# Second feed-forward norm: spreading the per-token inverse RMS through a transpose and a DRAM row instead of a PE replication, with the plain blocks around it reordered

A Trainium2 kernel in raw Bass, reviewed for correctness before it was run.

## The reference

~~~python
import math
import jax, jax.numpy as jnp
from jax import lax
import numpy as np
D_MODEL = 1024
BATCH = 1
SEQ = 512
DEPTH = 1
D_MIX = D_MODEL
MLSTM_WIDTH = D_MIX // 2
N_MLSTM_HEADS = 4
HEAD_DIM = MLSTM_WIDTH // N_MLSTM_HEADS
POOL_WIDTH = D_MIX - MLSTM_WIDTH
POOL_WINDOWS = (2, 4, 8, 16)
N_POOL_GROUPS = len(POOL_WINDOWS)
POOL_GROUP_DIM = POOL_WIDTH // N_POOL_GROUPS
CONV_WIDTH = 4
CHUNK = 64
D_FF = 2816
EPS = 1e-6
OFF_QK = 0
OFF_V = 2 * MLSTM_WIDTH
OFF_O = 3 * MLSTM_WIDTH
OFF_G = 4 * MLSTM_WIDTH
OFF_P = OFF_G + 2 * N_MLSTM_HEADS
D_IN_PROJ = OFF_P + POOL_WIDTH
kernel_name = "hymba_mlstm_pool_macaron"
def rmsnorm(x, g):
    xf = x.astype(jnp.float32)
    y = xf * lax.rsqrt(jnp.mean(xf * xf, axis=-1, keepdims=True) + EPS)
    return (y * g.astype(jnp.float32)).astype(x.dtype)
def swiglu(h, w_gate, w_up, w_down):
    return (jax.nn.silu(h @ w_gate) * (h @ w_up)) @ w_down
def causal_dwconv(u, w, b):
    k_w, c = w.shape
    y = lax.conv_general_dilated(
        u, w[:, None, :].astype(u.dtype), window_strides=(1,),
        padding=[(k_w - 1, 0)], dimension_numbers=('NWC', 'WIO', 'NWC'),
        feature_group_count=c)
    return y + b.astype(u.dtype)
def mlstm_chunkwise(q, k, v, i_pre, f_pre):
    bsz, s, nh, d = q.shape
    nc = s // CHUNK
    to_chunks = lambda t: t.reshape(bsz, nc, CHUNK, nh, d).transpose(0, 3, 1, 2, 4)
    gate_chunks = lambda t: t.reshape(bsz, nc, CHUNK, nh).transpose(0, 3, 1, 2)
    qc = to_chunks(q)
    kc = to_chunks(k) * (d ** -0.5)
    vc = to_chunks(v)
    ig = gate_chunks(i_pre)
    bcum = jnp.cumsum(jax.nn.log_sigmoid(gate_chunks(f_pre)), axis=-1)
    def step(carry, inp):
        c_st, n_st, m_st = carry
        k_c, v_c, b_c, i_c = inp
        g = b_c[..., -1]
        a = g[..., None] - b_c + i_c
        m_new = jnp.maximum(g + m_st, jnp.max(a, axis=-1))
        w = jnp.exp(a - m_new[..., None])
        decay = jnp.exp(g + m_st - m_new)
        c_new = decay[..., None, None] * c_st + jnp.einsum('bhlk,bhlv->bhkv', k_c * w[..., None], v_c)
        n_new = decay[..., None] * n_st + jnp.einsum('bhl,bhlk->bhk', w, k_c)
        return (c_new, n_new, m_new), (c_st, n_st, m_st)
    init = (jnp.zeros((bsz, nh, d, d), jnp.float32),
            jnp.zeros((bsz, nh, d), jnp.float32),
            jnp.zeros((bsz, nh), jnp.float32))
    xs = (jnp.moveaxis(kc, 2, 0), jnp.moveaxis(vc, 2, 0),
          jnp.moveaxis(bcum, 2, 0), jnp.moveaxis(ig, 2, 0))
    _, (c_prev, n_prev, m_prev) = lax.scan(step, init, xs)
    c_prev = jnp.moveaxis(c_prev, 0, 2)
    n_prev = jnp.moveaxis(n_prev, 0, 2)
    m_prev = jnp.moveaxis(m_prev, 0, 2)
    causal = jnp.tril(jnp.ones((CHUNK, CHUNK), dtype=bool))
    inter_log = bcum + m_prev[..., None]
    dlog = bcum[..., :, None] - bcum[..., None, :] + ig[..., None, :]
    dlog = jnp.where(causal, dlog, -jnp.inf)
    m_t = jnp.maximum(inter_log, jnp.max(dlog, axis=-1))
    dw = jnp.exp(dlog - m_t[..., None])
    inter_w = jnp.exp(inter_log - m_t)
    scores = jnp.einsum('bhcld,bhcsd->bhcls', qc, kc) * dw
    num = (jnp.einsum('bhcls,bhcsd->bhcld', scores, vc)
           + inter_w[..., None] * jnp.einsum('bhcld,bhcdv->bhclv', qc, c_prev))
    qn = jnp.sum(scores, axis=-1) + inter_w * jnp.einsum('bhcld,bhcd->bhcl', qc, n_prev)
    den = jnp.maximum(jnp.abs(qn), jnp.exp(-m_t))
    h = num / den[..., None]
    return h.transpose(0, 2, 3, 1, 4).reshape(bsz, s, nh * d)
def multiscale_pool(u, pool_w, pool_scale):
    bsz, s, _ = u.shape
    pos = jnp.arange(1, s + 1, dtype=jnp.int32)
    outs = []
    for gi, win in enumerate(POOL_WINDOWS):
        ug = u[..., gi * POOL_GROUP_DIM:(gi + 1) * POOL_GROUP_DIM].astype(jnp.float32)
        cs = jnp.cumsum(ug, axis=1)
        lag = jnp.pad(cs, ((0, 0), (win, 0), (0, 0)))[:, :s]
        count = jnp.minimum(pos, win).astype(jnp.float32)
        outs.append((cs - lag) / count[None, :, None] - ug)
    pooled = jnp.stack(outs, axis=2)
    mixed = jnp.einsum('bsgc,gcd->bsgd', pooled, pool_w.astype(jnp.float32))
    return mixed.reshape(bsz, s, POOL_WIDTH) * pool_scale.astype(jnp.float32)
def setup_inputs(seed: int = 0) -> dict:
    key = jax.random.key(seed)
    ks = jax.random.split(key, 24)
    nrm = lambda k, shape, scale: jax.random.normal(k, shape, jnp.float32) * scale
    gain = lambda k, shape: 1.0 + 0.1 * jax.random.normal(k, shape, jnp.float32)
    col_scale = jnp.ones((D_IN_PROJ,), jnp.float32).at[OFF_G:OFF_P].set(0.1)
    w_in = nrm(ks[5], (DEPTH, D_MODEL, D_IN_PROJ), D_MODEL ** -0.5) * col_scale
    b_i = nrm(ks[6], (DEPTH, N_MLSTM_HEADS), 0.1)
    b_f = jnp.linspace(3.0, 6.0, N_MLSTM_HEADS, dtype=jnp.float32)[None, :] + nrm(ks[7], (DEPTH, N_MLSTM_HEADS), 0.1)
    return {
        "x": nrm(ks[0], (BATCH, SEQ, D_MODEL), 1.0),
        "ffn1_norm": gain(ks[1], (DEPTH, D_MODEL)),
        "ffn1_w_gate": nrm(ks[2], (DEPTH, D_MODEL, D_FF), D_MODEL ** -0.5),
        "ffn1_w_up": nrm(ks[3], (DEPTH, D_MODEL, D_FF), D_MODEL ** -0.5),
        "ffn1_w_down": nrm(ks[4], (DEPTH, D_FF, D_MODEL), D_FF ** -0.5),
        "mix_norm": gain(ks[8], (DEPTH, D_MODEL)),
        "w_in": w_in,
        "b_gates": jnp.concatenate([b_i, b_f], axis=-1),
        "conv_w": nrm(ks[9], (DEPTH, CONV_WIDTH, 2 * MLSTM_WIDTH), CONV_WIDTH ** -0.5),
        "conv_b": nrm(ks[10], (DEPTH, 2 * MLSTM_WIDTH), 0.01),
        "mh_norm": gain(ks[11], (DEPTH, MLSTM_WIDTH)),
        "pool_w": nrm(ks[12], (DEPTH, N_POOL_GROUPS, POOL_GROUP_DIM, POOL_GROUP_DIM), POOL_GROUP_DIM ** -0.5),
        "pool_scale": gain(ks[13], (DEPTH, POOL_WIDTH)),
        "w_out": nrm(ks[14], (DEPTH, D_MIX, D_MODEL), D_MIX ** -0.5),
        "ffn2_norm": gain(ks[15], (DEPTH, D_MODEL)),
        "ffn2_w_gate": nrm(ks[16], (DEPTH, D_MODEL, D_FF), D_MODEL ** -0.5),
        "ffn2_w_up": nrm(ks[17], (DEPTH, D_MODEL, D_FF), D_MODEL ** -0.5),
        "ffn2_w_down": nrm(ks[18], (DEPTH, D_FF, D_MODEL), D_FF ** -0.5),
        "final_norm": gain(ks[19], (D_MODEL,)),
    }
def reference(x, ffn1_norm, ffn1_w_gate, ffn1_w_up, ffn1_w_down, mix_norm, w_in, b_gates,
              conv_w, conv_b, mh_norm, pool_w, pool_scale, w_out, ffn2_norm, ffn2_w_gate,
              ffn2_w_up, ffn2_w_down, final_norm):
    bsz, s, _ = x.shape
    for l in range(DEPTH):
        x = x + 0.5 * swiglu(rmsnorm(x, ffn1_norm[l]), ffn1_w_gate[l], ffn1_w_up[l], ffn1_w_down[l])
        h = rmsnorm(x, mix_norm[l])
        proj = h @ w_in[l]
        qk = jax.nn.silu(causal_dwconv(proj[..., OFF_QK:OFF_V], conv_w[l], conv_b[l]))
        q = qk[..., :MLSTM_WIDTH].astype(jnp.float32).reshape(bsz, s, N_MLSTM_HEADS, HEAD_DIM)
        k = qk[..., MLSTM_WIDTH:].astype(jnp.float32).reshape(bsz, s, N_MLSTM_HEADS, HEAD_DIM)
        v = proj[..., OFF_V:OFF_O].astype(jnp.float32).reshape(bsz, s, N_MLSTM_HEADS, HEAD_DIM)
        o_gate = jax.nn.sigmoid(proj[..., OFF_O:OFF_G].astype(jnp.float32))
        gates = proj[..., OFF_G:OFF_P].astype(jnp.float32) + b_gates[l].astype(jnp.float32)
        i_pre = gates[..., :N_MLSTM_HEADS]
        f_pre = gates[..., N_MLSTM_HEADS:]
        hm = mlstm_chunkwise(q, k, v, i_pre, f_pre).reshape(bsz, s, N_MLSTM_HEADS, HEAD_DIM)
        hm = hm * lax.rsqrt(jnp.mean(hm * hm, axis=-1, keepdims=True) + EPS)
        hm = o_gate * (hm.reshape(bsz, s, MLSTM_WIDTH) * mh_norm[l].astype(jnp.float32))
        hp = multiscale_pool(proj[..., OFF_P:], pool_w[l], pool_scale[l])
        mix = jnp.concatenate([hm, hp], axis=-1).astype(x.dtype) @ w_out[l]
        x = x + mix
        x = x + 0.5 * swiglu(rmsnorm(x, ffn2_norm[l]), ffn2_w_gate[l], ffn2_w_up[l], ffn2_w_down[l])
    return rmsnorm(x, final_norm)
_drawn_inputs = setup_inputs
def setup_inputs(seed=0):
    import zlib
    import numpy as np
    out = dict(_drawn_inputs(seed))
    spreads = {}
    factors = {'conv_b': 24.57}
    for name, (base, spread) in spreads.items():
        noise = np.random.default_rng([zlib.crc32(name.encode()), seed]).standard_normal(out[name].shape)
        drawn = base * np.exp(spread * noise) if base else spread * noise
        out[name] = __import__('jax').numpy.asarray(drawn.astype(out[name].dtype))
    for name, factor in factors.items():
        out[name] = (out[name] * factor).astype(out[name].dtype)
    return out
~~~

## The kernel before

This version passed the check below.

Parts that the change does not touch are left out, as marked.

~~~python
from contextlib import ExitStack
import numpy as np
import concourse.bass as bass
from concourse import mybir
F32 = mybir.dt.float32
F32R = mybir.dt.float32r
I32 = mybir.dt.int32
ALU = mybir.AluOpType
ACT = mybir.ActivationFunctionType
P = 128
T = 512
D = 1024
KD = D // P
FF = 2816
FB = FF // P
HEADS = 4
TB = T // P
EPS = 1e-6
ROOT_EPS = 1e-3
K_SCALE = float(P) ** -0.5
WINDOWS = (2, 4, 8, 16)
MAXWIN = 16
TINY = 1e-37
RSQRT_SEED = float(0x5F1FFFF9)
RSQRT_A, RSQRT_B = 0.703952253, 2.38924456
UNIT = 8 * P
SLOTS = 4
RAWS = 2
DN_UNITS = 3
PLAIN = (4, 2)
NSP = (FB - PLAIN[0], FB - PLAIN[1])
SB = (0, NSP[0])
UPP1 = 0
DN1 = UPP1 + 2 * PLAIN[0]
MIX = DN1 + DN_UNITS * KD
QK_UNIT = [MIX + i for i in (1, 2, 3, 4, 6, 7, 9, 10)]
V_UNIT = [MIX + i for i in (5, 8, 11, 12)]
O_UNIT = MIX + 13
PL_UNIT = O_UNIT + HEADS
WO_UNIT = PL_UNIT + HEADS
UPP2 = WO_UNIT + KD
DN2 = UPP2 + 2 * PLAIN[1]
N_UNITS = DN2 + DN_UNITS * KD
SUP = (N_UNITS, N_UNITS + 2 * NSP[0])
AFTER = (DN1, DN2)
N_ROWS = N_UNITS + 2 * (NSP[0] + NSP[1])
PLAIN_BANKS = ((0, 1), (2, 3), (4, 5), (6, 1))
HALF = T // 2
KH = KD // 2
PLACE = {1: 0, 5: 1, 6: 2, 2: 3, 7: 4, 4: 5, 3: 7}
T_OF = {7: 0, 6: 1, 4: 2}
STORES = ((0, 2), (2, 2), (4, 2), (6, 1), (7, 1))
LAST_STORES = ((0, 1), (1, 1), (2, 2), (4, 2), (6, 2))
FIRST_SQ = 1
WARMUPS = 4
SUMW = 64
STEPS = 10
LAST_STEPS = 4
IDLE = 4
FIRST_DVE = 5
HSTEPS = STEPS + 1
MEAN_AT = (4, 5, 4, 4, 4)
V_GAIN = 0
V_CONVW = V_GAIN + 4 * KD
V_CONVB = V_CONVW + 4 * KD
V_MH = V_CONVB + KD
V_PSC = V_MH + HEADS
V_BG = V_PSC + HEADS
V_MEAN_D = V_BG + 1
V_MEAN_H = V_MEAN_D + 1
V_INV = V_MEAN_H + 1
V_EPS = V_INV + HEADS * MAXWIN
N_VEC = V_EPS + 1
S_OFF = {0: 0, 1: 512, 3: 896, 2: 1024}
S_COLS = 1280
def build_layer(nc, weights, pool_w, x_t, vecs, consts, neg_rows, root_rows, norm_rows, out):
    ctx = ExitStack()
    with ctx:
        def sb(name, shape, dt=F32):
            return ctx.enter_context(nc.sbuf_tensor(name, shape, dt))
        def sem(name):
            return ctx.enter_context(nc.semaphore(name))
# ... lines 83 to 91 left out
        QK, VB, SC, PO, PW = 0, 8, 12, 15, 17
# ... lines 93 to 96 left out
        ones = sb("ones", [P, P])
        mask = sb("mask", [P, P])
        rcol = sb("rcol", [P, TB])
        ycol = sb("ycol", [P, TB])
# ... lines 101 to 108 left out
        with ExitStack() as ffn_only:
            xe_hi = ffn_only.enter_context(nc.sbuf_tensor("xe_hi", [P, 3, KH, HALF], F32R))
            xe_lo = ffn_only.enter_context(nc.sbuf_tensor("xe_lo", [P, 3, KH, HALF], F32R))
        with ExitStack() as start_only:
            first4 = start_only.enter_context(nc.sbuf_tensor("first4", [P, KD, T], F32))
# ... lines 114 to 116 left out
        root = sb("root", [P, 2, T])
        turned = sb("turned", [P, P])
        ps = ctx.enter_context(nc.psum_tensor("ps", [P, 8, T], F32))
        ccol, mcol = cols[:, 0:TB * HEADS], cols[:, TB * HEADS:]
# ... lines 121 to 132 left out
        XP = FB - KH
# ... lines 134 to 160 left out
        sq_made, ssq_made, ssq_zero = sem("sq_made"), sem("ssq_made"), sem("ssq_zero")
        ms_made, rep_made, rinv_made = sem("ms_made"), sem("rep_made"), sem("rinv_made")
        col_step = sem("col_step")
        gate_scaled, silu_made = sem("gate_scaled"), sem("silu_made")
# ... lines 165 to 187 left out
        half_made, qsq_made = sem("half_made"), sem("qsq_made")
        norm_turned, norm_out, norm_in = sem("norm_turned"), sem("norm_out"), sem("norm_in")
        turn_made, root_out, root_in = sem("turn_made"), sem("root_out"), [sem(f"root_in{i}") for i in range(2)]
        mix_hi_made, mix_made = sem("mix_hi_made"), sem("mix_made")
# ... lines 192 to 224 left out
        def _(sp):
# ... lines 226 to 231 left out
                sp.dma_start(first4[:, k], weights[k // 2, :, (k % 2) * T:(k % 2 + 1) * T]).then_inc(first_in[k], 16)
                if k > 0:
                    sp.dma_start(x[:, k], x_t[k * P:(k + 1) * P]).then_inc(x_in[k], 16)
            load(SLOTS, SLOTS)
            load(SLOTS + 1, SLOTS + 1)
            def load_block(p, s, j):
                n = SUP[p] + 2 * s + j // 2
                at = slice((j % 2) * T, (j % 2 + 1) * T)
                sp.dma_start(block_of(p, j), weights[bass.ds(n, 1), :, at].rearrange("a p n -> p (a n)")
                             ).then_inc(blk_in[j], 16)
            def strassen_blocks(p):
                q = AFTER[p]
                sp.wait_ge(lo_made, q - 1)
                load_block(p, 0, 0)
                load_block(p, 0, 1)
                sp.wait_ge(lo_made, q)
                load_block(p, 0, 2)
                load_block(p, 0, 3)
                with sp.Fori(1, NSP[p]) as s:
                    sp.wait_ge(s_made[3], s + SB[p])
                    load_block(p, s, 2)
                    sp.wait_ge(f_lo[1], s + SB[p])
                    load_block(p, s, 0)
                    sp.wait_ge(f_lo[4], s + SB[p])
                    load_block(p, s, 3)
                    sp.wait_ge(f_lo[2], s + SB[p])
                    load_block(p, s, 1)
                sp.wait_ge(f_lo[1], SB[p] + NSP[p])
                sp.wait_ge(f_lo[2], SB[p] + NSP[p])
                load(q, q)
                sp.wait_ge(s_made[3], SB[p] + NSP[p])
                sp.wait_ge(f_lo[4], SB[p] + NSP[p])
                load(q + 1, q + 1)
            def units(first, end):
                loops = (end - first) // RAWS
                with sp.Fori(0, loops) as it:
                    for j in range(RAWS):
                        sp.wait_ge(lo_made, it * RAWS + (first + j - RAWS + 1))
                        load(it * RAWS + (first + j), first + j)
                for n in range(first + loops * RAWS, end):
                    sp.wait_ge(lo_made, n - RAWS + 1)
                    load(n, n)
            def spread_norm(i):
                sp.wait_ge(norm_turned, i + 1)
                sp.dma_start(norm_rows[i].rearrange("(b p) -> b p", p=P), turned[0:TB]).then_inc(norm_out, 16)
                sp.wait_ge(norm_out, 16 * (i + 1))
                sp.dma_start(rinv[:], norm_rows[i:i + 1].partition_broadcast(P)).then_inc(norm_in, 16)
            units(SLOTS + RAWS, DN1)
            strassen_blocks(0)
            def spread_row(h):
                sp.dma_start(r_all[h % 2], neg_rows[h:h + 1].partition_broadcast(P)).then_inc(r_in[h % 2], 16)
            def unit(n):
                sp.wait_ge(lo_made, n - RAWS + 1)
                load(n, n)
            units(DN1 + RAWS, MIX + 6)
            spread_norm(0)
            units(MIX + 6, MIX + 15)
            sp.wait_ge(neg_made, 1)
            sp.dma_start(neg_rows, neg_m).then_inc(neg_out, 16)
            sp.wait_ge(neg_out, 16)
            spread_row(0)
            unit(MIX + 15)
            unit(MIX + 16)
# ... lines 295 to 302 left out
            def spread_root(h):
                sp.wait_ge(turn_made, h + 1)
                sp.dma_start(root_rows[h].rearrange("(b p) -> b p", p=P), turned[0:TB]).then_inc(root_out, 16)
                sp.wait_ge(root_out, 16 * (h + 1))
                if h >= 2:
# ... lines 308 to 331 left out
        def _(pe):
# ... lines 333 to 379 left out
            def mean_columns(stage):
                pe.wait_ge(ssq_made, KD * (stage + 1))
                for tb in range(TB):
                    mm = pe.matmul(ps_rep[:, tb:tb + 1], ssq[:, tb * P:(tb + 1) * P],
                                   scalar_of(V_MEAN_D), start=True, stop=True)
                mm.then_inc(ms_made, 1)
            def replicate(stage):
                pe.wait_ge(col_step, STEPS * (stage + 1))
                spread_columns(ps_rep, range(TB)).then_inc(rep_made, 1)
            def turn_norm(stage):
                pe.wait_ge(col_step, STEPS * (stage + 1))
                pe.transpose(ps[0:TB, 7, 0:P], ycol[:], ident[:]).then_inc(rep_made, 1)
            def ffn_up(base, p, stage, mean_at, rep_at):
                def plain(f):
                    def before(unit):
                        def hook(k):
                            if unit == 0:
                                pe.wait_ge(xg_made, KD * stage + k + 1)
                            if (unit, k) == mean_at:
                                mean_columns(stage)
                            if (unit, k) == rep_at:
                                replicate(stage)
                        return hook
                    if f <= 1 and base == 0:
                        if f == 0:
                            first_units()
                        return
                    for i in range(2):
                        n = base + 2 * f + i
                        if f == 3 and i == 1:
                            pe.wait_ge(prod_made, p * FB + 1)
                        column_block(n, n, ps[:, PLAIN_BANKS[f][i]], before(2 * f + i), plain=True, halves=n == SLOTS)
                def moving(i, k):
                    if i in T_OF:
                        return xe_hi[:, T_OF[i], k], xe_lo[:, T_OF[i], k]
                    k = k + KH if i in (2, 3) else k
                    at = slice(HALF, T) if i in (3, 5) else slice(0, HALF)
                    return xg_hi[:, k, at], xg_lo[:, k, at]
                def product(i, s, par, acc, first=False):
                    pe.wait_ge(f_lo[i], s + (SB[p] + 1))
# ... lines 420 to 434 left out
                def period(s, par, early=False, head=False):
                    if head:
                        pe.wait_ge(b11_made, 2 * (p + 1))
                        pe.wait_ge(te_made, 2 * KH * (p + 1))
                    if not early or PLAIN[p] == 4:
                        pe.wait_ge(prod_made, s + (p * FB + PLAIN[p] - 1))
                    product(1, s, par, ps_b[par], True)
                    if head and PLAIN[p] == 4:
                        pe.wait_ge(gate_scaled, p * FB + PLAIN[p])
                    if not early:
                        pe.wait_ge(c12_made, s + (SB[p] - 1))
                    product(5, s, par, ps_c[par], True)
                    if not head:
                        last_two(s - 1, 1 - par, (3,))
                    pe.wait_ge(p1_copied, s + (SB[p] + 1))
                    product(6, s, par, ps_b[par])
                    if not head:
                        last_two(s - 1, 1 - par, (4,))
                    if head:
                        pe.wait_ge(rinv_made, 1 + p)
                    else:
                        pe.wait_ge(c11_made, s + SB[p])
                    product(2, s, par, ps_a, True)
                    pe.wait_ge(u2_copied, s + (SB[p] + 1))
                    product(7, s, par, ps_b[par])
                for f in range(PLAIN[p]):
                    plain(f)
                period(0, 0, early=True, head=True)
                period(1, 1, early=True)
                with pe.Fori(1, NSP[p] // 2) as it:
                    period(it * 2, 0)
                    period(it * 2 + 1, 1)
                last_two(NSP[p] - 1, 1, (3, 4))
            def down_block(base, p, out_stage, d, j):
                acc = ps[:, 2 + j % 2]
                pe.wait_ge(ssq_made, d + (KD * (out_stage + 1) - 1))
                for f in range(FB):
                    n = base + DN_UNITS * j + f // KD
# ... lines 473 to 529 left out
            def mixer():
# ... lines 531 to 612 left out
                def mean_hook(k):
                    if k == 2:
                        mean_columns(1)
                    if k == KD - 1:
                        turn_norm(1)
                for n in range(MIX + 1, O_UNIT):
                    if n in QK_UNIT:
# ... lines 620 to 674 left out
                for ks in ((7, 6), (5,), (4,)):
                    for d in range(3):
                        if d > 0 or ks != (7, 6):
                            part(d, ks, last=ks == (4,))
                for d in range(3, KD):
                    n = WO_UNIT + d
                    if d >= 4:
                        pe.wait_ge(x_new, KD + d - 3)
                    column_block(n, n, ps[:, 4 + d % 4],
                                 m_hi=act_hi[:, QK:QK + KD], m_lo=act_lo[:, QK:QK + KD])
            pe.wait_ge(zeros_made, 1)
            for _ in range(WARMUPS):
                pe.matmul(ps_rep[:, 0:HALF], zeros[:, 0:P], zeros[:, 0:HALF], start=True, stop=True)
            pe.matmul(ps_rep[:, 0:P], zeros[:, 0:P], zeros[:, 0:P], start=True, stop=True)
            pe.wait_ge(vec_in, 16)
            ffn_up(UPP1, 0, 0, None, (4, 1))
            ffn_down(DN1, 0, 0, KD // 4)
            mixer()
            ffn_up(UPP2, 1, 2, (1, 2), (2, 0))
            ffn_down(DN2, 1, 2, KD // 4 - 1)
            last_blocks()
        @block.scalar
        def _(act):
            act.dma_start(vec[:], vecs).then_inc(vec_in, 16)
            act.preload_act_table_set("silu_and_others")
            def split_hi(k, seen, loads, first=False):
                act.wait_ge(raw_in[k % RAWS], loads * 16)
                if not first:
                    act.wait_ge(unit_used, seen - (SLOTS - 1))
                if k == MIX:
                    act.activation(gate_columns(w_hi[:, k % SLOTS], 0), gate_columns(raw[:, k % RAWS], 0), ACT.Copy
                                   ).then_inc(hi_made, 1)
                else:
                    act.activation(w_hi[:, k % SLOTS], raw[:, k % RAWS], ACT.Copy).then_inc(hi_made, 1)
            def prep_x(d, stage):
                if stage == 0:
                    act.wait_ge(x_in[d], 16)
                else:
                    act.wait_ge(x_new, KD * (stage - 1) + d + 1)
                if stage < 3:
                    hi = xg_hi[:, d] if stage == 1 else plain_x(d, 0)
                    act.activation(hi, x[:, d], ACT.Copy, scale=scalar_of(V_GAIN + stage * KD + d)
                                   ).then_inc(xhi_made, 1)
            def square_x(d, stage):
# ... lines 719 to 722 left out
            def terms_first(p, k):
                if k > 0:
                    act.wait_ge(t_step, 4 * (p * KH + k))
                act.activation(b1_sb, x[:, k], ACT.Copy, scale=scalar_of(V_GAIN + 2 * p * KD + k)).then_inc(b1_made, 1)
            def terms_hi(p, k):
                act.wait_ge(t_step, 4 * (p * KH + k) + 1)
                act.activation(xg_hi[:, k, HALF:T], tt[:, 0:HALF], ACT.Copy).then_inc(t_hi_made, 1)
                act.wait_ge(t_step, 4 * (p * KH + k) + 4)
                act.activation(xe_hi[:, :, k], tt[:, HALF:].rearrange("p (a n) -> p a n", n=HALF), ACT.Copy
                               ).then_inc(t_hi_made, 1)
            def own_block(p):
                act.wait_ge(xg_made, KD * 2 * p + KH)
                act.activation(xg_hi[:, 0:KH, 0:HALF], f32(act_hi[:, XP:FB, 0:HALF]), ACT.Copy).then_inc(b11_made, 1)
                act.activation(xg_lo[:, 0:KH, 0:HALF], f32(act_lo[:, XP:FB, 0:HALF]), ACT.Copy).then_inc(b11_made, 1)
            def ffn_up(base, p, stage):
                q = AFTER[p]
                def hi_of(i, s, par):
                    if i in (5, 6, 3, 7):
                        j = {5: 1, 6: 2, 7: 3, 3: 4}[i]
                        act.wait_ge(s_made[j], s + (SB[p] + 1))
                        src = s_sum[j]
                    else:
                        j = {1: 0, 2: 1, 4: 3}[i]
                        act.wait_ge(blk_in[j], s * 16 + 16 * (SB[p] + 1))
                        src = block_of(p, j)
                    act.activation(factor(i, par, p)[0], src, ACT.Copy).then_inc(f_hi[i], 1)
                def silu(f):
                    act.wait_ge(gate_scaled, f + (p * FB + 1))
                    act.activation(g_full, g_full, ACT.Silu).then_inc(silu_made, 1)
                def act_high(f):
                    act.wait_ge(prod_made, f + (p * FB + 1))
                    hi = act_hi[:, bass.ds(f, 1)].rearrange("p a n -> p (a n)")
                    act.activation(hi, u_full, ACT.Copy).then_inc(act_hi_made, 1)
                def split_after(j):
                    for i in ((1, 5), (6, 2), (7,), (3, 4))[j]:
# ... lines 758 to 761 left out
                    act.wait_ge(raw_in[n % RAWS], loads_of(n) * 16)
                    act.activation(w_hi[:, n % SLOTS], raw[:, n % RAWS], ACT.Copy).then_inc(hi_made, 1)
                def iteration(s, par, head=False, tail=False):
                    act.wait_ge(p_done[1], s + (SB[p] + 1))
                    act.activation(p1_sb[par], ps_b[par], ACT.Copy).then_inc(p1_copied, 1)
                    if head and p == 0:
                        act_high(PLAIN[p] - 1)
                    if not tail:
                        hi_of(1, s + 1, 1 - par)
                    act.wait_ge(p_done[5], s + (SB[p] + 1))
                    act.activation(p5_sb[par], ps_c[par], ACT.Copy).then_inc(p5_copied, 1)
                    if tail:
                        split_after(0)
                    else:
                        hi_of(5, s + 1, 1 - par)
                    if head:
                        act.wait_ge(unit_used, q)
                        hi_of(4, s + 1, 1 - par)
                    else:
                        act.wait_ge(p_done[3], s + SB[p])
                    hi_of(3, s, par)
                    act.wait_ge(p_done[6], s + (SB[p] + 1))
                    act.activation(u2_sb[par], ps_b[par], ACT.Copy).then_inc(u2_copied, 1)
                    if not tail:
                        hi_of(6, s + 1, 1 - par)
                    if not head:
                        silu(s + (PLAIN[p] - 1))
                    if not head and not tail:
                        act.wait_ge(p_done[4], s + SB[p])
                        hi_of(4, s + 1, 1 - par)
                    if not head:
                        act_high(s + (PLAIN[p] - 1))
                    if tail:
                        split_after(1)
                    else:
                        act.wait_ge(p_done[2], s + (SB[p] + 1))
                        hi_of(2, s + 1, 1 - par)
                        act.wait_ge(p_done[7], s + (SB[p] + 1))
                        hi_of(7, s + 1, 1 - par)
                if p == 0:
                    terms_first(0, 0)
                    act.wait_ge(raw_in[0], 16)
                    act.wait_ge(half_used, 1)
                    act.activation(w_hi[:, 0, 0:T], raw[:, 0, 0:T], ACT.Copy).then_inc(early_hi, 1)
                    terms_hi(0, 0)
                    terms_first(0, 1)
# ... lines 808 to 810 left out
                    act.wait_ge(unit_used, 1)
                    act.activation(w_hi[:, 0, T:], raw[:, 0, T:], ACT.Copy).then_inc(hi_made, 1)
                    split_hi(5, 5, loads_of(5))
                    silu(0)
                    split_hi(6, 6, loads_of(6))
                    act_high(0)
                    silu(1)
                    terms_hi(0, 2)
                    terms_first(0, 3)
                    split_hi(7, 7, loads_of(7))
                    act_high(1)
                    terms_hi(0, 3)
                    silu(2)
                    act.wait_ge(unit_used, q - 3)
                    hi_of(1, 0, 0)
                    hi_of(5, 0, 0)
                    act_high(2)
                else:
                    terms_hi(1, 3)
                    act.wait_ge(unit_used, q - 3)
                    hi_of(1, 0, 0)
                    hi_of(5, 0, 0)
                    silu(0)
                act.wait_ge(unit_used, q - 2)
                hi_of(6, 0, 0)
                if p == 1:
                    act_high(0)
                hi_of(2, 0, 0)
                act.wait_ge(unit_used, q - 1)
                if p == 0:
                    hi_of(4, 0, 0)
                    hi_of(7, 0, 0)
                    silu(PLAIN[p] - 1)
                else:
                    silu(PLAIN[p] - 1)
                    hi_of(7, 0, 0)
                    hi_of(4, 0, 0)
                    act_high(PLAIN[p] - 1)
                iteration(0, 0, head=True)
                iteration(1, 1)
                with act.Fori(1, NSP[p] // 2 - 1) as it:
                    iteration(it * 2, 0)
                    iteration(it * 2 + 1, 1)
                iteration(NSP[p] - 2, 0)
                iteration(NSP[p] - 1, 1, tail=True)
                silu(FB - 1)
                split_after(2)
                act_high(FB - 1)
                split_after(3)
            def out_blocks(base, per, stage):
                for d in range(KD):
# ... lines 862 to 876 left out
                    if stage == 3:
                        act.wait_ge(sq_made, KD * stage + d - FIRST_SQ + 1)
                        act.activation(x[:, d], x[:, d], ACT.Copy, scale=scalar_of(V_GAIN + 3 * KD + d)
                                       ).then_inc(gained, 1)
            def last_gains():
                for a in range(2):
                    at = slice(a * HALF, (a + 1) * HALF)
                    act.wait_ge(last_sq, a + 1)
                    if a == 1:
                        act.wait_ge(ms_made, 5)
                        act.activation(acol[:, 2:4], ps_rep[:, 2:4], ACT.Sqrt, bias=vec[:, V_EPS:V_EPS + 1]
                                       ).then_inc(root_made, 1)
                    act.activation(x[:, KD - 1, at], x[:, KD - 1, at], ACT.Copy,
                                   scale=scalar_of(V_GAIN + 4 * KD - 1)).then_inc(gained, 1)
                    if a == 0:
                        act.preload_act_table_set("sqrt_and_others")
            def turn_norm_out(i):
                act.wait_ge(rep_made, i + 2)
                if i >= 1:
                    act.wait_ge(root_out, 16 * HEADS)
                act.activation(turned[0:TB], ps[0:TB, 7, 0:P], ACT.Copy).then_inc(norm_turned, 1)
            def mixer():
                nxt = [MIX + SLOTS]
                def split_next():
                    split_hi(nxt[0], nxt[0], loads_of(nxt[0]))
                    nxt[0] += 1
                split_next()
                act.preload_act_table_set("natural_log_exp_and_others")
                turn_norm_out(0)
                fr = slice(32, 32 + HEADS)
                act.wait_ge(g_dve, 1)
                act.activation(arena[fr, 1], arena[fr, 0], ACT.Abs, bias=vec[fr, V_BG:V_BG + 1]).then_inc(g_act, 1)
                act.wait_ge(g_act, 1)
                act.activation(arena[fr, 1], arena[fr, 1], ACT.Exp, scale=-1.0).then_inc(g_act, 1)
                act.wait_ge(g_act, 2)
                act.activation(arena[fr, 1], arena[fr, 1], ACT.Ln, bias=ones[fr, 0:1]).then_inc(g_act, 1)
                def finish_qk(i):
                    h, is_k = i // 2, i % 2
                    act.wait_ge(conv_done, i + 1)
                    act.activation(work[:, 2 + i % 2], work[:, 2 + i % 2], ACT.Silu).then_inc(qk_silu, 1)
                    act.wait_ge(qk_silu, i + 1)
                    act.activation(act_hi[:, QK + h + HEADS * is_k], work[:, 2 + i % 2], ACT.Copy,
                                   scale=K_SCALE if is_k else 1.0).then_inc(qk_hi_made, 1)
                pending = None
# ... lines 921 to 960 left out
                def probs_hi(h):
                    act.wait_ge(p_made, h + 1)
                    if h >= 1:
                        act.wait_ge(num_made, h)
                    act.activation(p_hi, probs, ACT.Copy).then_inc(p_hi_made, 1)
                def square_num(h):
                    act.wait_ge(num_made, h + 1)
# ... lines 968 to 976 left out
                def turn_out(h):
# ... lines 978 to 980 left out
                    else:
                        act.wait_ge(norm_out, 16)
                    act.activation(turned[0:TB], ps[0:TB, 7, 0:P], ACT.Copy).then_inc(turn_made, 1)
                def mixed_hi(h):
                    act.wait_ge(hm_made, h + 1)
                    act.wait_ge(half_made, 1)
                    act.activation(act_hi[:, QK + h], t1[h % 2], ACT.Copy, scale=half_mh[:, h:h + 1]
                                   ).then_inc(mix_hi_made, 1)
                def pool_hi(i):
                    act.wait_ge(pool_done, i + 1)
                    if i >= 2:
                        act.wait_ge(pm_made, i - 1)
                    act.activation(act_hi[:, PO + i % 2], pool_sums[i % 2][(HEADS - i) % 2], ACT.Copy).then_inc(pool_hi_made, 1)
                def pool_mixed_hi(i):
                    g = HEADS - 1 - i
                    act.wait_ge(pm_made, i + 1)
                    act.activation(act_hi[:, QK + HEADS + g], ps[:, 2 + i % 2], ACT.Copy,
                                   scale=scalar_of(V_PSC + g)).then_inc(pmx_hi, 1)
                weights_of(0)
                for tb in range(TB):
                    act.wait_ge(unit_used, V_UNIT[3] + 1)
                    act.activation(act_hi[:, VB + tb], ps[:, v_bank[tb]], ACT.Copy, scale=rcol[:, tb:tb + 1]
                                   ).then_inc(v_hi_made, 1)
                probs_hi(0)
# ... lines 1005 to 1007 left out
                act.wait_ge(pw_in, 16)
                act.activation(act_hi[:, PW], arena[:, 4], ACT.Copy).then_inc(pw_hi_made, 1)
                weights_of(1)
                square_num(0)
# ... lines 1012 to 1044 left out
            for k in range(KD):
                if k == 0:
                    act.wait_ge(vec_in, 16)
                else:
                    act.wait_ge(first_in[k], 16)
                    act.activation(first_w(w_hi, k), first4[:, k].rearrange("p (a n) -> p a n", n=P), ACT.Copy
                                   ).then_inc(first_hi if k < KD - SLOTS else hi_made, 1)
                prep_x(k, 0)
                if k == 0:
                    act.activation(ssq, x[:, 0], ACT.Square).then_inc(ssq_made, 1)
                else:
                    square_x(k, 0)
            ffn_up(UPP1, 0, 0)
            out_blocks(DN1, DN_UNITS, 1)
            mixer()
            out_blocks(WO_UNIT, 1, 2)
            ffn_up(UPP2, 1, 2)
            out_blocks(DN2, DN_UNITS, 3)
        @block.gpsimd
        def _(pool):
            pool.wait_ge(x_in[3], 16)
            for i, t in enumerate((ident, ones, mask)):
                pool.dma_start(t[:], consts[i]).then_inc(const_in, 16)
            pool.wait_ge(const_in, 16 * 3)
# ... lines 1069 to 1116 left out
        def _(dve):
# ... lines 1118 to 1157 left out
            def inverse_rms(stage, c=slice(0, TB)):
# ... lines 1159 to 1164 left out
                if stage == 1:
                    dve.tensor_copy(rcol[:], ycol[:])
            def norm_spread(i):
                dve.wait_ge(norm_in, 16 * (i + 1))
            def take_rinv(stage):
                dve.wait_ge(rep_made, stage + 1)
                dve.tensor_copy(rinv[:], ps_rep).then_inc(rinv_made, 1)
                dve.wait_ge(rinv_made, 1 + stage // 2)
            def terms(p, k):
                at = 4 * (p * KH + k)
# ... lines 1175 to 1195 left out
            def ffn_up(base, p, stage):
# ... lines 1197 to 1211 left out
                def sum_4(s, first=False):
# ... lines 1213 to 1216 left out
                    dve.tensor_tensor(s_sum[4], block_of(p, 1), s_sum[2], ALU.subtract).then_inc(s_made[4], 1)
                def lo_of(i, s, par):
                    src = {1: block_of(p, 0), 2: block_of(p, 1), 4: block_of(p, 3),
                           5: s_sum[1], 6: s_sum[2], 7: s_sum[3], 3: s_sum[4]}[i]
# ... lines 1221 to 1223 left out
                def act_low(f):
# ... lines 1225 to 1227 left out
                    dve.tensor_tensor(lo, u_full, f32(hi), ALU.subtract).then_inc(act_made, 1)
                def plain_gate(f):
                    if f > 0:
                        dve.wait_ge(prod_made, p * FB + f)
                    dve.wait_ge(unit_used, base + 2 * f + 1)
                    dve.tensor_tensor(g_full, ps[:, PLAIN_BANKS[f][0]], rinv[:], ALU.mult).then_inc(gate_scaled, 1)
                def plain_product(f):
                    dve.wait_ge(silu_made, f + (p * FB + 1))
                    dve.wait_ge(unit_used, base + 2 * f + 2)
# ... lines 1237 to 1262 left out
                def iteration(s, par, head=False, tail=False):
                    if not tail:
# ... lines 1265 to 1268 left out
                        sum_2(s + 1)
                        lo_of(1, s + 1, 1 - par)
                        lo_of(5, s + 1, 1 - par)
                    if head:
                        lo_of(4, s + 1, 1 - par)
                    else:
                        gate(s - 1, 1 - par)
                    if tail:
                        split_lo(q, q)
                    lo_of(3, s, par)
                    if not tail:
                        lo_of(6, s + 1, 1 - par)
                        sum_4(s + 1)
                    if not head:
                        product(s - 1, 1 - par)
                    if not head and not tail:
                        lo_of(4, s + 1, 1 - par)
                    corner_11(s, par)
                    if not head:
                        act_low(s + (PLAIN[p] - 1))
                    if not tail:
                        lo_of(2, s + 1, 1 - par)
                    corner_22(s, par)
                    if tail:
                        split_lo(q + 1, q + 1)
                    else:
                        lo_of(7, s + 1, 1 - par)
                if p == 0:
                    terms(0, 0)
# ... lines 1298 to 1304 left out
                    terms_lo(0, 1)
                    take_rinv(stage)
                    plain_gate(0)
                    split_lo(5, 5)
                    plain_product(0)
                    plain_gate(1)
                    split_lo(6, 6)
                    terms(0, 2)
                    act_low(0)
                    plain_product(1)
                    terms_lo(0, 2)
                    split_lo(7, 7)
                    terms(0, 3)
                    act_low(1)
                    plain_gate(2)
                    terms_lo(0, 3)
                    plain_product(2)
                else:
                    inverse_rms(stage)
                    terms_lo(1, 3)
                sum_1(0)
                sum_3(0, True)
                sum_2(0)
                if p == 1:
                    take_rinv(stage)
                    plain_gate(0)
                lo_of(1, 0, 0)
                lo_of(5, 0, 0)
                if p == 1:
                    plain_product(0)
                else:
                    act_low(2)
                lo_of(6, 0, 0)
                sum_4(0, True)
                if p == 1:
                    act_low(0)
                    lo_of(2, 0, 0)
                else:
                    lo_of(2, 0, 0)
                    lo_of(4, 0, 0)
                plain_gate(PLAIN[p] - 1)
                lo_of(7, 0, 0)
                if p == 1:
                    lo_of(4, 0, 0)
                plain_product(PLAIN[p] - 1)
                if p == 1:
                    act_low(PLAIN[p] - 1)
                iteration(0, 0, head=True)
                iteration(1, 1)
                with dve.Fori(1, NSP[p] // 2 - 1) as it:
                    iteration(it * 2, 0)
                    iteration(it * 2 + 1, 1)
                iteration(NSP[p] - 2, 0)
                iteration(NSP[p] - 1, 1, tail=True)
                gate(NSP[p] - 1, 1)
# ... lines 1360 to 1392 left out
            def mixer():
# ... lines 1394 to 1399 left out
                R = slice(0, HEADS)
                fr = slice(32, 32 + HEADS)
                gsc, lf = arena[:, 0], arena[:, 2]
                def gates_in():
# ... lines 1404 to 1407 left out
                    dve.wait_ge(g_sum, 2)
                    norm_spread(0)
                    dve.tensor_tensor(arena[0:36, 0], arena[0:36, 1], rinv[0:36, :], ALU.mult).then_inc(g_dve, 1)
                    dve.wait_ge(g_dve, 1)
# ... lines 1412 to 1664 left out
def kernel(**inputs):
# ... lines 1666 to 1717 left out
    args = [nc.dram_tensor(k, v.shape, F32, kind="ExternalInput").ap() for k, v in arrays.items()]
    out = nc.dram_tensor("out", (2, P, KD, HALF), F32, kind="ExternalOutput").ap()
    neg_rows = nc.dram_tensor("neg_rows", (HEADS, T), F32, kind="Internal").ap()
    root_rows = nc.dram_tensor("root_rows", (HEADS, T), F32, kind="Internal").ap()
    norm_rows = nc.dram_tensor("norm_rows", (2, T), F32, kind="Internal").ap()
# ... lines 1723 to 1726 left out
~~~

## The change

The inverse RMS before the second feed-forward was replicated over partitions by the PE into bank 7 and then copied to `rinv` by the Vector engine. The change uses the mixer norm's route instead. The PE transposes `ycol`, ScalarE copies the four rows to SBUF, and SP writes them to `norm_rows[1]` and reads them back broadcast into `rinv`. `mask`, no longer needed once the mixer is over, holds the rows, and the first Strassen factors are prepared ahead of the first plain gate so that the DMA round trip is hidden.

~~~diff
--- before.py
+++ after.py
@@ -246,8 +246,10 @@
                 load_block(p, 0, 1)
                 sp.wait_ge(lo_made, q)
                 load_block(p, 0, 2)
                 load_block(p, 0, 3)
+                if p == 1:
+                    spread_norm(1)
                 with sp.Fori(1, NSP[p]) as s:
                     sp.wait_ge(s_made[3], s + SB[p])
                     load_block(p, s, 2)
                     sp.wait_ge(f_lo[1], s + SB[p])
@@ -272,9 +274,10 @@
                     sp.wait_ge(lo_made, n - RAWS + 1)
                     load(n, n)
             def spread_norm(i):
                 sp.wait_ge(norm_turned, i + 1)
-                sp.dma_start(norm_rows[i].rearrange("(b p) -> b p", p=P), turned[0:TB]).then_inc(norm_out, 16)
+                sp.dma_start(norm_rows[i].rearrange("(b p) -> b p", p=P),
+                             (turned, mask)[i][0:TB]).then_inc(norm_out, 16)
                 sp.wait_ge(norm_out, 16 * (i + 1))
                 sp.dma_start(rinv[:], norm_rows[i:i + 1].partition_broadcast(P)).then_inc(norm_in, 16)
             units(SLOTS + RAWS, DN1)
             strassen_blocks(0)
@@ -397,9 +400,9 @@
                                 pe.wait_ge(xg_made, KD * stage + k + 1)
                             if (unit, k) == mean_at:
                                 mean_columns(stage)
                             if (unit, k) == rep_at:
-                                replicate(stage)
+                                replicate(stage) if p == 0 else turn_norm(stage)
                         return hook
                     if f <= 1 and base == 0:
                         if f == 0:
                             first_units()
@@ -450,9 +453,9 @@
                     product(6, s, par, ps_b[par])
                     if not head:
                         last_two(s - 1, 1 - par, (4,))
                     if head:
-                        pe.wait_ge(rinv_made, 1 + p)
+                        pe.wait_ge(rinv_made if p == 0 else norm_turned, 1 + p)
                     else:
                         pe.wait_ge(c11_made, s + SB[p])
                     product(2, s, par, ps_a, True)
                     pe.wait_ge(u2_copied, s + (SB[p] + 1))
@@ -689,9 +692,9 @@
             pe.wait_ge(vec_in, 16)
             ffn_up(UPP1, 0, 0, None, (4, 1))
             ffn_down(DN1, 0, 0, KD // 4)
             mixer()
-            ffn_up(UPP2, 1, 2, (1, 2), (2, 0))
+            ffn_up(UPP2, 1, 2, (1, 2), (1, 7))
             ffn_down(DN2, 1, 2, KD // 4 - 1)
             last_blocks()
         @block.scalar
         def _(act):
@@ -828,15 +831,16 @@
                 else:
                     terms_hi(1, 3)
                     act.wait_ge(unit_used, q - 3)
                     hi_of(1, 0, 0)
+                    turn_norm_out(1)
                     hi_of(5, 0, 0)
-                    silu(0)
                 act.wait_ge(unit_used, q - 2)
                 hi_of(6, 0, 0)
+                hi_of(2, 0, 0)
                 if p == 1:
+                    silu(0)
                     act_high(0)
-                hi_of(2, 0, 0)
                 act.wait_ge(unit_used, q - 1)
                 if p == 0:
                     hi_of(4, 0, 0)
                     hi_of(7, 0, 0)
@@ -893,9 +897,9 @@
             def turn_norm_out(i):
                 act.wait_ge(rep_made, i + 2)
                 if i >= 1:
                     act.wait_ge(root_out, 16 * HEADS)
-                act.activation(turned[0:TB], ps[0:TB, 7, 0:P], ACT.Copy).then_inc(norm_turned, 1)
+                act.activation((turned, mask)[i][0:TB], ps[0:TB, 7, 0:P], ACT.Copy).then_inc(norm_turned, 1)
             def mixer():
                 nxt = [MIX + SLOTS]
                 def split_next():
                     split_hi(nxt[0], nxt[0], loads_of(nxt[0]))
@@ -1324,22 +1328,20 @@
                     terms_lo(1, 3)
                 sum_1(0)
                 sum_3(0, True)
                 sum_2(0)
-                if p == 1:
-                    take_rinv(stage)
-                    plain_gate(0)
                 lo_of(1, 0, 0)
                 lo_of(5, 0, 0)
-                if p == 1:
-                    plain_product(0)
-                else:
+                if p == 0:
                     act_low(2)
                 lo_of(6, 0, 0)
                 sum_4(0, True)
                 if p == 1:
+                    norm_spread(1)
+                    plain_gate(0)
+                    lo_of(2, 0, 0)
+                    plain_product(0)
                     act_low(0)
-                    lo_of(2, 0, 0)
                 else:
                     lo_of(2, 0, 0)
                     lo_of(4, 0, 0)
                 plain_gate(PLAIN[p] - 1)
~~~

## The check

The check is the build for the chip, then a run in the instruction-level simulator with its race detector on. The run must end, and the outputs must be finite and agree with the reference within bounds. The ways it can end:

A. it passes
B. a data race: two accesses to the same memory (SBUF, PSUM or DRAM) that nothing orders, a PSUM bank conflict among them
C. a semaphore race: a wait that different increments can meet, or an increment or clear that is not ordered with a wait and can change what the wait sees
D. deadlock or hang: instructions wait on each other for ever, whether the build finds the cycle, the simulator stops, or the run times out
E. NaN or inf turns up in an output or on the way
F. wrong values: finite, but they differ from the reference by more than the check allows
G. a read of memory that was never written or still holds another tile's data, or an access out of bounds
H. the build refuses the kernel: no space, an operand or instruction that the hardware rules do not allow, or a check of the builder such as low-precision accumulation
I. the chip stops the program with an error

## The review, before the run

**PSUM banks, the riskiest part.** Before the change, Vector ran `plain_gate(0)` ahead of `lo_of(1, 0, 0)` and `lo_of(5, 0, 0)`. PE products 1 and 5 of period 0 were therefore implicitly ordered after the read of bank 0. That order is now gone, and for p = 1 `period(0, 0, early=True, head=True)` skips both the `prod_made` and `gate_scaled` waits.
- Product 6 waits for `p1_copied`. ScalarE produces that only after `act_high(1)`, hence after both plain products. Only products 1 and 5, into `ps_b[0]` and `ps_c[0]`, run early.
- The old order already let both run before `plain_product(0)`, `plain_gate(1)` and `plain_product(1)` (banks 1, 2, 3). Since that version passed, neither target is in those banks.
- Bank 0 is the one left open. `if head and PLAIN[p] == 4: pe.wait_ge(gate_scaled, ...)` points to bank 6 for `ps_c[0]`.
- The `PLAIN[p] == 4` exception on `prod_made` suggests bank 4 or 5 for `ps_b[0]`, since only four plain blocks reach those banks. The definitions are not shown, so this place deserves the least trust.
- Period 1 needs `f_lo[1]` at SB+2, which still follows `plain_product(1)`.

**Bank 7.** `turn_norm(2)` waits for `col_step` 30, so the mean columns have been read. ScalarE reads `ps[0:TB, 7, 0:P]` after `rep_made` 3. Product 2 overwrites the bank only after `norm_turned` 2. This is safe.

**Semaphore counts.**
- `rep_made` is 1 from `replicate(0)`, 2 from `turn_norm(1)` and 3 from `turn_norm(2)`; `turn_norm_out(1)` waits for 3.
- `norm_turned` reaches 2; SP and PE wait for 2.
- `norm_out` and `norm_in` each go from 16 to 32. Their first DMAs are known complete before the second ones are issued.
- `rinv_made` now stops at 1. The only visible wait for 2 was replaced; a hidden wait would hang.

**`mask`.** `turned` is allocated after the `ffn_only` stack closes, so it probably shares bytes with `xe_hi`/`xe_lo`, which are live here. `mask` belongs to the outer context. Mixer readers of `mask` precede Vector's `col_step` 30 or the PE transpose, directly or through the mixer's output, and ScalarE's write follows both. The SP read waits for `norm_turned`.

**`rinv`.** The broadcast DMA comes after `col_step` 30, hence after Vector's mixer reads. `norm_spread(1)` precedes `plain_gate(0)`, the first new reader. The next rewrite of `ycol` is ordered through `norm_in`.

**Deadlock.**
- SP issues all four s = 0 block loads before `spread_norm(1)`, so `hi_of` and the sums are fed.
- PE reaches unit 1, k = 7, needing only `col_step`; Vector runs `inverse_rms` first.
- ScalarE does `hi_of(1)`, the turn, `hi_of(5)`, `hi_of(6)`, `hi_of(2)`, then `silu(0)`.
- Vector does `lo_of(1)`, `lo_of(5)`, `lo_of(6)`, `sum_4`, `norm_spread`, `plain_gate(0)`, `lo_of(2)`, `plain_product(0)`. No cycle appears.

**Factor slots and raw blocks.** `hi_of(2)` still follows `unit_used` q-2, and the low halves inherit this through `f_hi`. `sum_4(0)` still precedes `lo_of(2)`, so reloading block 1 after `f_lo[2]` is safe. The p = 0 order is unchanged.

**Shapes and numerics.** `mask[0:TB]` is [4, 128], matching `"(b p) -> b p"`. Row 1 of `norm_rows` (2, 512) is fully written before it is read. The route and layout are those already used for the mixer norm. `spread_norm` is defined before `strassen_blocks(0)` is called.

A: 76%, B: 13%, C: 2%, D: 4%, E: 1%, F: 2%, G: 1%, H: 1%, I: 0%.

Forecast: A.

## The result

The version passed the check. It also gave the right result on a Trainium2 chip.

## An earlier try

An earlier version of this change read memory that it had not written, or went out of bounds:

~~~text
RuntimeError: Attempt to read data for sbuf tensor xe_lo (id: 32) accessed memory that's potentially conflicting with
  - turned (line 80, 
~~~

From that version to this one:

~~~diff
--- before.py
+++ after.py
@@ -269,19 +269,20 @@
                 with sp.Fori(0, loops) as it:
                     for j in range(RAWS):
                         sp.wait_ge(lo_made, it * RAWS + (first + j - RAWS + 1))
                         load(it * RAWS + (first + j), first + j)
                 for n in range(first + loops * RAWS, end):
                     sp.wait_ge(lo_made, n - RAWS + 1)
                     load(n, n)
             def spread_norm(i):
                 sp.wait_ge(norm_turned, i + 1)
-                sp.dma_start(norm_rows[i].rearrange("(b p) -> b p", p=P), turned[0:TB]).then_inc(norm_out, 16)
+                sp.dma_start(norm_rows[i].rearrange("(b p) -> b p", p=P),
+                             (turned, mask)[i][0:TB]).then_inc(norm_out, 16)
                 sp.wait_ge(norm_out, 16 * (i + 1))
                 sp.dma_start(rinv[:], norm_rows[i:i + 1].partition_broadcast(P)).then_inc(norm_in, 16)
             units(SLOTS + RAWS, DN1)
             strassen_blocks(0)
             def spread_row(h):
                 sp.dma_start(r_all[h % 2], neg_rows[h:h + 1].partition_broadcast(P)).then_inc(r_in[h % 2], 16)
             def unit(n):
                 sp.wait_ge(lo_made, n - RAWS + 1)
                 load(n, n)
@@ -891,19 +892,19 @@
                                        ).then_inc(root_made, 1)
                     act.activation(x[:, KD - 1, at], x[:, KD - 1, at], ACT.Copy,
                                    scale=scalar_of(V_GAIN + 4 * KD - 1)).then_inc(gained, 1)
                     if a == 0:
                         act.preload_act_table_set("sqrt_and_others")
             def turn_norm_out(i):
                 act.wait_ge(rep_made, i + 2)
                 if i >= 1:
                     act.wait_ge(root_out, 16 * HEADS)
-                act.activation(turned[0:TB], ps[0:TB, 7, 0:P], ACT.Copy).then_inc(norm_turned, 1)
+                act.activation((turned, mask)[i][0:TB], ps[0:TB, 7, 0:P], ACT.Copy).then_inc(norm_turned, 1)
             def mixer():
                 nxt = [MIX + SLOTS]
                 def split_next():
                     split_hi(nxt[0], nxt[0], loads_of(nxt[0]))
                     nxt[0] += 1
                 split_next()
                 act.preload_act_table_set("natural_log_exp_and_others")
                 turn_norm_out(0)
                 fr = slice(32, 32 + HEADS)
~~~

## Which parts matter

Each of these was run through the same check:

- the change without its part at lines 276 to 401 (from `sp.dma_start(norm_rows[i].rearrange("(b p) -> b p", p=P), turned[0:TB]`) of the kernel before: read memory that it had not written, or went out of bounds ("RuntimeError: Attempt to read data for sbuf tensor turned (id: 38) accessed memory that's potentially conflicting with /   - xe_lo (line 111, ")
- the change without its part at lines 454 to 454 (from `pe.wait_ge(rinv_made, 1 + p)`) of the kernel before: deadlocked ("DeadlockException: Deadlock detected! / simulate(): machine quiescent with 5 timeline(s) still parked — deadlock: /   core 0 I-2491: parked on SemWait { wait: SyncWait { sync_type: semaphore, id: 139, ant_name: Some("rinv_made"), wait_mode: sem_ge_imm, wait_value: Some(2), wait_reg: None }, receive_overhead_ns: 12 }")
- the change without its part at lines 897 to 897 (from `act.activation(turned[0:TB], ps[0:TB, 7, 0:P], ACT.Copy).then_inc(norm`) of the kernel before: read memory that it had not written, or went out of bounds ("RuntimeError: Attempt to read data for sbuf tensor xe_lo (id: 32) accessed memory that's potentially conflicting with /   - turned (line 80, ")

## Why

**Where the rows are kept.** The mixer norm keeps its four transposed rows in `turned`. In the second feed-forward those bytes are not free: the tool names `turned` and `xe_lo` as conflicting, and `xe_lo` feeds the products listed in `T_OF`. The version writes `(turned, mask)[i][0:TB]`, and `mask` comes from `ctx`, outside the `ffn_only` stack.

Three runs decide this point:
- The earlier try used `turned` on both sides, and a read of `xe_lo` was refused.
- Without the ScalarE part at line 897, ScalarE again wrote `turned`, and a read of `xe_lo` was refused.
- Without the part at lines 276 to 401, SP read `turned` as its DMA source, and that read was refused as conflicting with `xe_lo`. That part also holds the choice of `turn_norm(stage)` at line 401, so in this run PE replicated instead of transposing.

So writer and reader had to move together. Had the guard been silent, moving only one would have sent bytes to DRAM that ScalarE had not produced for this norm (not run).

**The release of bank 7.** Before, PE waited on `rinv_made` before product 2 of the head period, because Vector read the replicated values out of PSUM. Now ScalarE is the reader, and the wait is `pe.wait_ge(rinv_made if p == 0 else norm_turned, 1 + p)`. `norm_turned` is 1 after `turn_norm_out(0)` and 2 after `turn_norm_out(1)`, so 2 is met.

With the old wait, PE stops in `period(0, 0, early=True, head=True)` before product 2. The second increment came from `take_rinv(stage)` in Vector's `p == 1` branch, after `sum_2(0)`, and the change removed it. No engine holds the increment back; it no longer exists. The run shows exactly this: `rinv_made` parked at `wait_value: Some(2)`.

**`rinv` and the DRAM row.** SP waits for `norm_turned` 2, writes `norm_rows[1]`, waits for `norm_out` 32, then broadcasts into `rinv`. Vector waits for `norm_in` 32 in `norm_spread(1)` before `plain_gate(0)`. Vector's mixer reads of `rinv` precede `col_step` 30, which PE awaits before the transpose. Omitting `norm_spread(1)` would leave `plain_gate(0)` unordered with the DMA (not run).

**The reordering on two engines.** Vector now runs `lo_of(6, 0, 0)` before `plain_gate(0)` and `lo_of(2, 0, 0)` before `plain_product(0)`. A low half subtracts the high half that ScalarE makes. ScalarE therefore had to move too: it now runs `hi_of(6)` and `hi_of(2)`, then `silu(0)` and `act_high(0)`.

In the old ScalarE order, `silu(0)` stood ahead of `hi_of(6)`. ScalarE would wait there for `gate_scaled`, whose increment stands behind `lo_of(6)` on Vector, which needs `hi_of(6)`. That would be a cycle (not run; the waits inside `lo_of` are left out).

SP issues all four first block loads before `spread_norm(1)`. Of these loads ScalarE needs only the first, for `hi_of(1)`, before `turn_norm_out(1)`. SP therefore does not wait on work that needs a load it has not issued.

**What is not settled.** Products 1 and 5 of the head period can now run before `plain_gate(0)` reads bank 0. The race detector found nothing, which fits `ps_b[0]` and `ps_c[0]` lying in other banks, but their definitions are left out. The mixer's readers of `mask` are also left out; the pass is the evidence that they are ordered before ScalarE's write. The wait `act.wait_ge(root_out, 16 * HEADS)` stands before a write that goes to `mask`, not to `turned`; whether it is needed was not run.

## On a chip

The version gave the right result on a Trainium2 chip, but a simulator pass alone leaves open how long the DRAM round trip really takes and whether the reordered work hides it; no timing is shown. That the row read cannot overtake the row write rests on the code, `sp.wait_ge(norm_out, 16 * (i + 1))`, and on the Trainium skill's page "DMA: Bandwidth & Descriptors", which says that only the full completion count orders a dependent DMA.

## The review in hindsight

The forecast was right. The deciding step was the `mask` paragraph: it saw that `turned` is allocated after the `ffn_only` stack closes and "probably shares bytes with `xe_hi`/`xe_lo`". The earlier try and two of the runs with a part left out confirm the overlap with `xe_lo`.

The count of `rinv_made` was also right. The review noted that it stops at 1 and that the only visible wait for 2 was replaced; another, `dve.wait_ge(rinv_made, 1 + stage // 2)` inside `take_rinv`, went with the removed call. The run without that replacement hung on precisely that wait, and the pass shows that no hidden wait for 2 remained.

It named bank 0 as the least trusted place and argued from the `PLAIN[p] == 4` guards that the early products lie elsewhere. That is an inference from guards, since the definitions are left out, and the pass agrees with it.

There is one real gap. The deadlock paragraph lists the ScalarE and Vector orders and says that no cycle appears, but does not say that moving `silu(0)` behind `hi_of(6)` is what prevents one.

## What to carry to other kernels

When a scratch buffer from one phase is borrowed in another, check from the allocation stacks what else holds its bytes there, and move its writer and its DMA reader together. When the reader of a PSUM bank changes engine, follow every wait on the old reader's semaphore: a wait left on an increment that was removed can hang, as the run here did. A DRAM round trip needs the full completion count between its write and its read.
